# A change to a kernel

A Trainium2 kernel in Tile for eight cores. Each change is traced through the code before it is run; then its result is given, and at the end why.

## The inputs

From the reference program:

~~~python
D_MODEL = 1024
BATCH = 1
SEQ = 1024
DEPTH = 1
HEAD_DIM = 64
A_GROUPS = 12
A_WIDTH = A_GROUPS * HEAD_DIM
A_CHUNK = 128
B_BLOCKS = 12
B_WIDTH = 768
B_BLOCK_DIM = B_WIDTH // B_BLOCKS
B_CONV = 4
RG_C = 8.0
C_HEADS = 12
C_WIDTH = C_HEADS * HEAD_DIM
C_CONFIGS = ((128, 1), (512, 4), (2048, 16))
ATT_BLOCK = 128
N_BUCKETS = 32
MAX_DISTANCE = 2048
N_BRANCH = 3
D_FF = 2816
FFN_CONV = 3
EPS = 1e-6
NEG_INF = -1e30
IN_COLS = 2 * A_WIDTH + 2 * B_WIDTH + 3 * C_WIDTH + N_BRANCH * D_MODEL
kernel_name = "hybrid_gated_parallel_mixers"
_first_inputs = setup_float32
~~~

The reference program's inputs, by name, type and shape, before any split over the cores:

~~~text
x: bfloat16 [1, 1024, 1024]
c: bfloat16 [1, 1024]
w_ada: bfloat16 [1, 1024, 6144]
b_ada: bfloat16 [1, 6144]
norm1: bfloat16 [1, 1024]
w_in: bfloat16 [1, 1024, 8448]
a_ln: bfloat16 [1, 768]
a_ws: bfloat16 [1, 12, 128, 128]
a_bs: bfloat16 [1, 12, 128]
b_conv_w: bfloat16 [1, 4, 768]
b_conv_b: bfloat16 [1, 768]
b_wa: bfloat16 [1, 12, 64, 64]
b_ba: bfloat16 [1, 768]
b_wx: bfloat16 [1, 12, 64, 64]
b_bx: bfloat16 [1, 768]
b_lam: bfloat16 [1, 768]
rel_table: bfloat16 [32, 12]
p_a: bfloat16 [1, 768, 1024]
p_b: bfloat16 [1, 768, 1024]
p_c: bfloat16 [1, 768, 1024]
w_out: bfloat16 [1, 1024, 1024]
norm2: bfloat16 [1, 1024]
f_wgate: bfloat16 [1, 1024, 2816]
f_wup: bfloat16 [1, 1024, 2816]
f_conv_w: bfloat16 [1, 3, 2816]
f_conv_b: bfloat16 [1, 2816]
f_wdown: bfloat16 [1, 2816, 1024]
final_norm: bfloat16 [1024]
~~~

## The kernel

This version passes the check below.

~~~python
import math
import numpy as np
import ml_dtypes
import concourse.bass as bass
from concourse import mybir
BF = mybir.dt.bfloat16
F32 = mybir.dt.float32
AF = mybir.ActivationFunctionType
OP = mybir.AluOpType
C8 = ("core_a", "core_b", "hbm")
GROUPS = [list(range(8))]
EPS = 1e-6
U_LEN = 1152
def input_shard_spec():
    return {
        "x": (None, C8, None),
        "f_wgate": (None, None, C8),
        "f_wup": (None, None, C8),
        "f_conv_w": (None, None, C8),
        "f_conv_b": (None, C8),
    }
def _bucket(dist):
    max_exact = 16
    d = np.maximum(dist, 1).astype(np.float32)
    large = max_exact + (np.log(d / max_exact) / np.log(2048 / max_exact) * 16).astype(np.int32)
    large = np.minimum(large, 31)
    return np.where(dist < max_exact, dist, large).astype(np.int32)
def _consts():
    bf = ml_dtypes.bfloat16
    y = np.arange(U_LEN)
    d = 1023 - y
    c = ((d >= 0) & (d <= 128)).astype(int) + ((d >= 0) & (d <= 512) & (d % 4 == 0)) + ((d >= 0) & (d % 16 == 0))
    b = _bucket(np.maximum(d, 0))
    oh = np.zeros((128, U_LEN), np.float32)
    ok = c > 0
    oh[b[ok], y[ok]] = 1.0
    lc = np.where(ok, np.log(np.maximum(c, 1)), 0.0).astype(np.float32)
    hi = lc.astype(bf).astype(np.float32)
    mid = (lc - hi).astype(bf).astype(np.float32)
    lo = (lc - hi - mid).astype(bf).astype(np.float32)
    oh[32], oh[33], oh[34] = hi, mid, lo
    oh[35] = np.where(ok, 0.0, -1e30)
    ident = np.eye(128, dtype=np.float32)
    tri = np.triu(np.ones((128, 128), np.float32))
    ind = np.zeros((128, 768), np.float32)
    for g in range(12):
        ind[g, g * 64:(g + 1) * 64] = 1.0
    ones = np.ones((128, 128), np.float32)
    main = np.concatenate([ident, tri, ones, ident[::-1]], axis=1).astype(bf)
    side = np.concatenate([oh, ind], axis=1)[:36].astype(bf)
    return main, side
def kernel(tc, ins, outs):
    nc = tc.nc
    main_c, side_c = _consts()
    main_d = nc.inline_tensor(main_c, name="main_tab")
    side_d = nc.inline_tensor(side_c, name="side_tab")
    u_d = nc.dram_tensor("u_scratch", [2, U_LEN], F32)
    g2_d = nc.dram_tensor("g2_scratch", [1024], F32)
    x = ins["x"]
    out = outs[0]
    w_in = ins["w_in"][0].rearrange("(k p) n -> p k n", p=128)
    w_ada = ins["w_ada"][0].rearrange("(p j) n -> p j n", j=8)
    g = nc.gpsimd
    sy = nc.sync
    def after(dma, on):
        tc.add_manual_dep(dma.ins, on.ins.name, mybir.DependencyInfo(mybir.DependencyClass.Sync, mybir.DependencyReason.DATA), reason="hold back")
        return dma
    def bcast(dst, src, name, **pat):
        with tc.collective(replica_groups=GROUPS, shared_outs=[dst], sems=1, stream=name) as cc:
            (recv,) = cc.sems
            n = cc.remote_dma_broadcast_einops(dst, src, remote_sem=recv, **pat)
            cc.wait_inc(recv, n, acquire=[dst])
            return cc.last_trigger
    def a2a(dst, src, name):
        pat = "R p S f -> S p R f" if len(dst.shape) == 3 else "R p S b f -> S p R b f"
        return bcast(dst, src, name, rearrange=pat)
    def ag(dst, src, name):
        pat = "R p f -> S p R f" if len(dst.shape) == 3 else "R p b f -> S p R b f"
        return bcast(dst, src, name, repeat=pat)
    with tc.sbuf_pool(name="pers", bufs=1) as pers, \
            tc.psum_pool(name="ps_mm", bufs=2) as psm, \
            tc.psum_pool(name="ps_s", bufs=2) as pss, \
            tc.psum_pool(name="ps_t", bufs=2) as pst, \
            tc.manual_schedule(engines={mybir.EngineType.PE, mybir.EngineType.Activation, mybir.EngineType.DVE, mybir.EngineType.SP}):
        def mm_tile(shape=(128, 512), dt=F32):
            return psm.tile(list(shape), dt, name="mm", tag="mm")
        def big_tile(shape, dt=F32):
            return pss.tile(list(shape), dt, name="sps", tag="s")
        def t_tile(shape, dt=F32):
            return pst.tile(list(shape), dt, name="tps", tag="t")
        xo = pers.tile([128, 1024], BF, name="xo")
        sy.dma_start(xo[:], x[0, :, :])
        con = pers.tile([128, 512], BF, name="con")
        sy.dma_start(con[:], main_d[:, :])
        cT = pers.tile([128, 8], BF, name="cT")
        nc.scalar.dma_start(cT[:], ins["c"][:, :].rearrange("o (p j) -> p (o j)", j=8))
        ident, tri, ones, flip = (con[:, i * 128:(i + 1) * 128] for i in range(4))
        vra = pers.tile([32, 128], BF, name="vra")
        vr = pers.tile([32, 128], BF, name="vr")
        nc.vector.memset(vra[:], 0.0)
        nc.vector.memset(vr[:], 0.0)
        nc.scalar.dma_start(vra[0:8, :], ins["norm1"][0].rearrange("(k p) -> k p", p=128))
        pidS = nc.sync.partition_id()
        hpS = pidS % 6
        bs = pers.tile([12, 128], BF, name="bs")
        vr2 = pers.tile([4, 384], BF, name="vr2")
        nc.vector.memset(vr2[:], 0.0)
        ind = pers.tile([12, 768], BF, name="ind")
        g.dma_start(vr2[0:3, 0:352], ins["f_conv_w"][0])
        g.dma_start(vr2[3:4, 0:352], ins["f_conv_b"][:, :])
        g.dma_start(vr[8:16, :], ins["norm2"][0].rearrange("(k p) -> k p", p=128))
        mhalf = pers.tile([128, 8], F32, name="mhalf")
        nc.vector.memset(mhalf[:], -0.5)
        epsc = pers.tile([128, 1], F32, name="epsc")
        nc.vector.memset(epsc[:], EPS)
        vca = pers.tile([128, 32], F32, name="vca")
        vc = pers.tile([128, 32], F32, name="vc")
        vf = pers.tile([128, 3, 4], F32, name="vf")
        adaL = pers.tile([128, 6], F32, name="adaL")
        ada1 = pers.tile([128, 8, 2], F32, name="ada1")
        ada2 = pers.tile([128, 8, 4], F32, name="ada2")
        adaf = ada2[:].rearrange("p r i -> p (r i)")
        G1, SH2, SC2, G2 = (adaf[:, 8 * i:8 * i + 8] for i in range(4))
        SH1, SC1 = (ada1[:].rearrange("p r i -> p (r i)")[:, 8 * i:8 * i + 8] for i in range(2))
        s1 = pers.tile([128, 8], F32, name="s1")
        s2 = pers.tile([128, 8], F32, name="s2")
        g1h = pers.tile([128, 8], F32, name="g1h")
        sp4 = pers.tile([128, 2], F32, name="sp4")
        hb = pers.tile([128, 2], F32, name="hb")
        xTo = pers.tile([128, 8, 128], F32, name="xTo")
        identf = pers.tile([128, 128], F32, name="identf")
        wsT = pers.tile([128, 12, 128], BF, name="wsT")
        BB = pers.tile([128, 2, 1024], F32, name="BB", tag="BB")
        relx = pers.tile([36, 2], BF, name="relx")
        wab = pers.tile([128, 2, 128], BF, name="wab")
        aln = pers.tile([128, 768], BF, name="aln")
        fnb = pers.tile([128, 1024], BF, name="fnb")
        qz = pers.tile([128, 2, 1024], BF, name="qz", tag="QZ")
        wp = pers.tile([128, 3, 6, 1024], BF, name="wp", tag="A")
        wo = pers.tile([128, 8, 1024], BF, name="wo", tag="WO")
        wg = pers.tile([128, 8, 352], BF, name="wg")
        wu = pers.tile([128, 8, 352], BF, name="wu")
        adst = pers.tile([128, 8, 192], BF, name="adst")
        gdst = pers.tile([128, 8, 3, 128], BF, name="gdst")
        gflat = gdst[:].rearrange("p r j t -> p (r j) t")
        bdst = pers.tile([128, 8, 128], BF, name="bdst")
        cdst = pers.tile([128, 8, 128], BF, name="cdst")
        tr = pers.tile([128, 2, 1024], F32, name="tr", tag="TM")
        vln = pers.tile([128, 768], BF, name="vln")
        oa = pers.tile([128, 768], BF, name="oa")
        oT = pers.tile([128, 2, 6, 128], BF, name="oT")
        st6 = pers.tile([128, 2, 6], F32, name="st6")
        mv = pers.tile([128, 2], F32, name="mv")
        ra = pers.tile([128, 1], F32, name="ra")
        x0 = pers.tile([128, 1], F32, name="x0")
        nc.vector.memset(relx[:], 1.0)
        nc.vector.memset(wab[:], 0.0)
        nc.vector.memset(qz[64:128, 0, :], 0.0)
        nc.vector.memset(qz[0:64, 1, :], 0.0)
        with tc.sbuf_pool(name="ph1", bufs=1) as ph1:
            xnT = ph1.tile([128, 8, 1024], BF, name="xnT")
            wB = [ph1.tile([128, 8, 128], BF, name=f"wB{j}", tag=f"wB{j}") for j in range(4)]
            wT = ph1.tile([128, 8, 320], BF, name="wT")
            wG = ph1.tile([128, 8, 384], BF, name="wG")
            wsn = ph1.tile([128, 12, 128], BF, name="wsn")
            cond = ph1.tile([128, 8], BF, name="cond")
            with tc.sbuf_pool(name="ph0", bufs=1) as ph0:
                wada = ph0.tile([128, 8, 256], BF, name="wada")
                sy.dma_start(wada[:], w_ada[:, :, bass.ds(pidS * 256, 256)])
                xA = [ph0.tile([128, 8, 4, 128], BF, name=f"xA{i}") for i in range(2)]
                def load_b(j):
                    return sy.dma_start(wB[j][:], w_in[:, :, bass.ds(hpS * 128 + 1536 + 768 * j, 128)])
                sy.dma_start(vra[8:10, :], ins["b_ada"][:, bass.ds(pidS * 256, 256)].rearrange("o (s c) -> (o s) c", c=128))
                load_b(0)
                sy.dma_start(vr[22:26, :], ins["b_conv_w"][0, :, bass.ds(hpS * 128, 128)])
                for i, nm in enumerate(("b_conv_b", "b_ba", "b_bx", "b_lam")):
                    sy.dma_start(vr[26 + i:27 + i, :], ins[nm][:, bass.ds(hpS * 128, 128)])
                sy.dma_start(vr[18:22, :], ins["b_ada"][:, bass.ds(pidS * 512 + 2048, 512)].rearrange("o (s c) -> (o s) c", c=128))
                sy.dma_start(relx[0:32, :], ins["rel_table"][:, bass.ds(hpS * 2, 2)])
                for w, nm in enumerate(("b_wa", "b_wx")):
                    for j in range(2):
                        sy.dma_start(wab[64 * j:64 * j + 64, w, 64 * j:64 * j + 64],
                                     ins[nm][0, bass.ds(hpS * 2 + j, 1), :, :].rearrange("o i j -> i (o j)"))
                nc.scalar.preload_act_table_set("natural_log_exp_and_others")
                junk = ph0.tile([128, 1024], BF, name="junk")
                ssq = ph0.tile([128, 4], F32, name="ssq")
                nc.scalar.activation(junk[:, 0:512], xo[:, 0:512], AF.Square, accum_out=ssq[:, 0:1])
                nc.vector.scalar_tensor_tensor(junk[:, 512:], xo[:, 512:], 1.0, xo[:, 512:], op0=OP.mult, op1=OP.mult, accum_out=ssq[:, 1:2])
                nc.vector.tensor_tensor(ssq[:, 2:3], ssq[:, 0:1], ssq[:, 1:2], op=OP.add)
                nc.scalar.activation(ssq[:, 3:4], ssq[:, 2:3], AF.Ln, bias=epsc[:], scale=1.0 / 1024)
                nc.scalar.activation(ssq[:, 3:4], ssq[:, 3:4], AF.Exp, scale=-0.5)
                th = ph0.tile([128, 8], F32, name="th")
                nc.vector.tensor_scalar(th[:], cT[:], -80.0, None, op0=OP.max)
                nc.scalar.activation(th[:], th[:], AF.Exp, scale=-1.0)
                xs = ph0.tile([128, 1024], BF, name="xs")
                nc.vector.tensor_scalar(xs[:], xo[:], ssq[:, 3:4], None, op0=OP.mult)
                nc.vector.tensor_scalar(th[:], th[:], 1.0, None, op0=OP.add)
                nc.vector.reciprocal(th[:], th[:])
                nc.vector.tensor_tensor(cond[:], cT[:], th[:], op=OP.mult)
                xT = ph0.tile([128, 8, 128], BF, name="xT")
                tps = t_tile((128, 8, 128), BF)
                trig = []
                for hf in range(2):
                    sl = slice(4 * hf, 4 * hf + 4)
                    for k in range(4 * hf, 4 * hf + 4):
                        nc.tensor.transpose(tps[:, k, :], xs[:, k * 128:(k + 1) * 128], ident)
                    if hf == 0:
                        nc.vector.tensor_copy(xT[:, sl, :], tps[:, sl, :])
                    else:
                        nc.scalar.activation(xT[:, sl, :], tps[:, sl, :], AF.Copy)
                    trig.append(ag(xA[hf][:], xT[:, sl, :], f"X{hf}"))
                    if hf == 0:
                        vps = mm_tile((128, 32), BF)
                        nc.tensor.transpose(vps[:], vra[:], ident[0:32, 0:32])
                        nc.vector.tensor_copy(vca[:], vps[:])
                        aps = mm_tile((128, 8))
                        for s in range(2):
                            for j in range(8):
                                nc.tensor.matmul(aps[:, s:s + 1], lhsT=wada[:, j, s * 128:(s + 1) * 128], rhs=cond[:, j:j + 1], start=j == 0, stop=j == 7)
                        nc.vector.tensor_tensor(adaL[:, 0:2], aps[:, 0:2], vca[:, 8:10], op=OP.add)
                        ag(ada1[:], adaL[:, 0:2], "ada1")
                ps = big_tile((128, 1024), BF)
                for k in range(8):
                    nc.tensor.transpose(ps[:, k * 128:(k + 1) * 128], xo[:, k * 128:(k + 1) * 128], ident)
                nc.scalar.activation(xTo[:].rearrange("p k t -> p (k t)"), ps[:], AF.Copy)
                nc.vector.scalar_tensor_tensor(s1[:], SC1, 1.0, vca[:, 0:8], op0=OP.add, op1=OP.mult)
                last = trig[1]
                side = ph0.tile([36, U_LEN], BF, name="side")
                after(load_b(2), last)
                after(sy.dma_start(side[:], side_d[:, 0:U_LEN]), last)
                after(load_b(3), last)
                after(load_b(1), last)
                for i, col in enumerate((pidS * 96, pidS * 96 + 768)):
                    after(sy.dma_start(wT[:, :, 96 * i:96 * i + 96], w_in[:, :, bass.ds(col, 96)]), last)
                after(sy.dma_start(wT[:, :, 192:320], w_in[:, :, bass.ds(hpS * 128 + 4608, 128)]), last)
                def wpart(b, hf):
                    nm = ("p_a", "p_b", "p_c")[b]
                    return lambda: sy.dma_start(wp[:, b, 3 * hf:3 * hf + 3], ins[nm][0].rearrange("(k p) n -> p k n", p=128)[:, 3 * hf:3 * hf + 3])
                def wopart(hf):
                    return lambda: sy.dma_start(wo[:, 4 * hf:4 * hf + 4], ins["w_out"][0].rearrange("(k p) n -> p k n", p=128)[:, 4 * hf:4 * hf + 4])
                wada2 = []
                def load_ada2():
                    for j in range(4):
                        wada2.append(ph1.tile([128, 2, 512], BF, name=f"wadb{j}", tag=f"wB{j}"))
                        d = sy.dma_start(wada2[j][:], w_ada[:, 2 * j:2 * j + 2, bass.ds(pidS * 512 + 2048, 512)])
                    return d
                after(sy.dma_start(bs[:], ins["a_bs"][0]), last)
                after(sy.dma_start(ind[:], side_d[0:12, U_LEN:]), last)
                loads = [
                    lambda: sy.dma_start(wG[:], w_in[:, :, bass.ds(pidS * 384 + 5376, 384)]),
                    lambda: sy.dma_start(wsn[:], ins["a_ws"][0].rearrange("g t s -> t g s")),
                    load_ada2,
                    lambda: sy.dma_start(aln[:], ins["a_ln"][0:1, :].broadcast_to([128, 768])),
                ] + [wpart(b, hf) for b in range(3) for hf in range(2)] + [wopart(0), wopart(1)] + [
                    lambda: sy.dma_start(wg[:], ins["f_wgate"][0].rearrange("(k p) n -> p k n", p=128)),
                    lambda: sy.dma_start(wu[:], ins["f_wup"][0].rearrange("(k p) n -> p k n", p=128)),
                    lambda: sy.dma_start(fnb[:], ins["final_norm"][:].unsqueeze(0).broadcast_to([128, 1024])),
                ]
                def more(inst, n=1):
                    for _ in range(n):
                        if loads:
                            after(loads.pop(0)(), inst)
                def modulate(k):
                    src = xA[k // 4][:, :, k % 4, :]
                    dst = xnT[:, k, :].rearrange("p (r t) -> p r t", t=128)
                    if k % 4 == 2:
                        nc.scalar.activation(dst, src, AF.Identity, bias=SH1[:, k:k + 1], scale=s1[:, k:k + 1])
                    else:
                        nc.vector.tensor_scalar(dst, src, s1[:, k:k + 1], SH1[:, k:k + 1], op0=OP.mult, op1=OP.add)
                mx = ph1
                def proj(w, n):
                    ps = mm_tile()
                    for k in range(8):
                        nc.tensor.matmul(ps[:], lhsT=w[:, k, :], rhs=xnT[:, k, n * 512:(n + 1) * 512], start=k == 0, stop=k == 7)
                    return ps
                xp = mx.tile([128, 3 + 1024], BF, name="xp")
                nc.vector.memset(xp[:, 0:3], 0.0)
                bps = [mm_tile() for n in range(2)]
                for hf in range(2):
                    for k in range(4 * hf, 4 * hf + 4):
                        modulate(k)
                    for n in range(2):
                        for k in range(4 * hf, 4 * hf + 4):
                            nc.tensor.matmul(bps[n][:], lhsT=wB[0][:, k, :], rhs=xnT[:, k, n * 512:(n + 1) * 512], start=k == 0, stop=k == 7)
                vps = t_tile((128, 32), BF)
                nc.tensor.transpose(vps[:], vr[:], ident[0:32, 0:32])
                nc.vector.tensor_copy(vc[:], vps[:])
                ps = t_tile((128, 12), BF)
                for t in range(3):
                    nc.tensor.transpose(ps[:, 4 * t:4 * t + 4], vr2[:, t * 128:(t + 1) * 128], ident[0:4, 0:4])
                nc.vector.tensor_copy(vf[:].rearrange("p t j -> p (t j)"), ps[:])
                nc.vector.tensor_copy(identf[:], ident)
                lm = ph0.tile([128, 4], F32, name="lm")
                nc.vector.tensor_scalar(lm[:, 0:1], vc[:, 29:30], -1.0, 0.0, op0=OP.mult, op1=OP.max)
                nc.vector.scalar_tensor_tensor(lm[:, 1:2], lm[:, 0:1], 2.0, vc[:, 29:30], op0=OP.mult, op1=OP.add)
                nc.scalar.activation(lm[:, 2:3], lm[:, 1:2], AF.Exp, scale=-1.0)
                nc.scalar.activation(lm[:, 3:4], lm[:, 2:3], AF.Ln, bias=1.0)
                nc.vector.tensor_tensor(lm[:, 0:1], lm[:, 0:1], lm[:, 3:4], op=OP.add)
                nc.vector.tensor_scalar(sp4[:, 0:1], lm[:, 0:1], 4.0, None, op0=OP.mult)
                nc.vector.tensor_scalar(sp4[:, 1:2], lm[:, 0:1], -4.0, None, op0=OP.mult)
                nc.vector.tensor_scalar(hb[:], vc[:, 27:29], 0.5, None, op0=OP.mult)
                nc.scalar.preload_act_table_set("exp_and_others")
                for n in range(2):
                    nc.scalar.activation(xp[:, 3 + n * 512:3 + (n + 1) * 512], bps[n][:], AF.Copy)
                us = ph0.tile([2, U_LEN], F32, name="us")
                for n in range(3):
                    ups = t_tile((2, 384))
                    nc.tensor.matmul(ups[:], lhsT=relx[:], rhs=side[:, n * 384:(n + 1) * 384], start=True, stop=True)
                    nc.vector.tensor_scalar(us[:, n * 384:(n + 1) * 384], ups[:], -1.0, None, op0=OP.mult)
                g.dma_start(u_d[:, :], us[:])
                for h in range(2):
                    g.dma_start(BB[:, h, :], bass.AP(u_d, h * U_LEN, [[1, 128], [1, 1024]]))
            with tc.sbuf_pool(name="mix", bufs=1, reuse_waits="tile") as mx:
                xb = mx.tile([128, 1024], BF, name="xb")
                c1 = mx.tile([128, 1024], F32, name="c1")
                av = mx.tile([128, 1024], F32, name="av")
                c2, xi = tr[:, 0, :], tr[:, 1, :]
                kT = mx.tile([128, 1024], BF, name="kT")
                gb = mx.tile([128, 1024], BF, name="gb")
                asrc = mx.tile([128, 8, 192], BF, name="asrc")
                vv = mx.tile([128, 8, 2, 65], BF, name="vv")
                bsrc = mx.tile([128, 8, 128], BF, name="bsrc")
                csrc = mx.tile([128, 8, 128], BF, name="csrc")
                gsrc = mx.tile([128, 8, 3, 128], BF, name="gsrc")
                nc.vector.memset(vv[:, :, :, 64:65], 1.0)
                nc.vector.tensor_scalar(c1[:], xp[:, 3:1027], vc[:, 25:26], vc[:, 26:27], op0=OP.mult, op1=OP.add)
                nc.vector.scalar_tensor_tensor(c1[:], xp[:, 2:1026], vc[:, 24:25], c1[:], op0=OP.mult, op1=OP.add)
                for n in range(2):
                    ps = proj(wB[2], n)
                    sl = slice(n * 512, (n + 1) * 512)
                    for h in range(2):
                        r_ = slice(64 * h, 64 * h + 64)
                        dst = qz[r_, h, sl].rearrange("p (b t) -> p b t", t=128)[:, :, ::-1]
                        src = ps[r_, :].rearrange("p (b t) -> p b t", t=128)
                        nc.scalar.activation(dst, src, AF.Copy, scale=-0.125)
                nc.vector.scalar_tensor_tensor(c1[:], xp[:, 1:1025], vc[:, 23:24], c1[:], op0=OP.mult, op1=OP.add)
                nc.vector.scalar_tensor_tensor(xb[:], xp[:, 0:1024], vc[:, 22:23], c1[:], op0=OP.mult, op1=OP.add)
                for n in range(2):
                    ps = proj(wB[3], n)
                    i_ = nc.scalar.activation(kT[:, n * 512:(n + 1) * 512], ps[:], AF.Copy)
                    more(i_)
                for w in range(2):
                    for n in range(2):
                        ps = t_tile((128, 512))
                        nc.tensor.matmul(ps[:], lhsT=wab[:, w, :], rhs=xb[:, n * 512:(n + 1) * 512], start=True, stop=True)
                        nc.scalar.activation(tr[:, w, n * 512:(n + 1) * 512], ps[:], AF.Tanh, bias=hb[:, w:w + 1], scale=0.5)
                def gate(b, n, chunk):
                    ps = mm_tile()
                    for k in range(8):
                        nc.tensor.matmul(ps[:], lhsT=wG[:, k, b * 128:(b + 1) * 128], rhs=xnT[:, k, n * 512:(n + 1) * 512], start=k == 0, stop=k == 7)
                        if chunk and k % 2 == 1 and k < 7:
                            yield .53
                    more(nc.scalar.activation(gsrc[:, 4 * n:4 * n + 4, b, :], ps[:].rearrange("p (s t) -> p s t", t=128), AF.Tanh, scale=0.5))
                    yield .53
                nc.scalar.activation(av[:], tr[:, 0, :], AF.Exp, bias=sp4[:, 1:2], scale=sp4[:, 1:2])
                nc.scalar.activation(c2, tr[:, 0, :], AF.Tanh, bias=sp4[:, 0:1], scale=sp4[:, 0:1])
                nc.vector.scalar_tensor_tensor(xi, tr[:, 1, :], 1.0, xb[:], op0=OP.add, op1=OP.mult)
                nc.vector.tensor_tensor(c1[:], av[:], av[:], op=OP.mult)
                nc.vector.scalar_tensor_tensor(c1[:], c1[:], 1.0, c2, op0=OP.add, op1=OP.mult)
                for n in range(2):
                    list(gate(0, n, False))
                nc.scalar.activation(c1[:], c1[:], AF.Sqrt)
                nc.vector.tensor_copy(x0[:], xi[:, 0:1])
                nc.vector.scalar_tensor_tensor(xi, c1[:], 0.5, xi, op0=OP.mult, op1=OP.mult)
                nc.vector.tensor_scalar(xi[:, 0:1], x0[:], 0.5, None, op0=OP.mult)
                nc.vector.tensor_tensor_scan(c1[:], av[:], xi, 0.0, op0=OP.mult, op1=OP.add)
                for n in range(2):
                    ps = proj(wB[1], n)
                    i_ = nc.scalar.activation(gb[:, n * 512:(n + 1) * 512], ps[:], AF.Gelu_apprx_tanh)
                    more(i_)
                nc.vector.tensor_tensor(bsrc[:].rearrange("p s t -> p (s t)"), c1[:], gb[:], op=OP.mult)
                a2a(bdst[:], bsrc[:], "B")
                for t in range(8):
                    ps = mm_tile((128, 320))
                    for k in range(8):
                        nc.tensor.matmul(ps[:], lhsT=xnT[:, k, t * 128:(t + 1) * 128], rhs=wT[:, k, :], start=k == 0, stop=k == 7)
                    i_ = nc.scalar.activation(asrc[:, t, :], ps[:, 0:192], AF.Gelu_apprx_tanh)
                    nc.scalar.activation(vv[:, t, :, 0:64], ps[:, 192:320].rearrange("p (h e) -> p h e", h=2), AF.Copy)
                    if t in (0, 3, 6):
                        more(i_)
                a2a(adst[:], asrc[:], "A")
                SP_, PB, PT, ST, OPS = {}, {}, {}, {}, {}
                at = tc.sbuf_pool(name="att", bufs=2)
                with at as at:
                    def S(qb):
                        w = (qb + 1) * 128
                        for h in range(2):
                            sps = SP_[h] = big_tile((128, 1024))
                            for n in range(0, w, 512):
                                e = min(n + 512, w)
                                nc.tensor.matmul(sps[:, n:e], lhsT=qz[:, h, qb * 128:(qb + 1) * 128], rhs=kT[:, n:e], start=True, stop=True)
                    SBT = {}
                    def TT(qb, h):
                        w = (qb + 1) * 128
                        if h == 0:
                            ST[qb] = at.tile([128, 4], F32, name="st")
                        sb = SBT[h] = at.tile([128, 1024], F32, name="sb")
                        nc.vector.tensor_tensor_reduce(sb[:, 0:w], SP_[h][:, 0:w], BB[:, h, 896 - qb * 128:1024], 1.0, 3e38, OP.add, OP.min, ST[qb][:, h:h + 1])
                    def E(qb, h):
                        w = (qb + 1) * 128
                        pb = PB[h] = at.tile([128, 1024], BF, name=f"pb{h}", bufs=1)
                        return nc.scalar.activation(pb[:, 0:w], SBT[h][:, 0:w], AF.Exp, bias=ST[qb][:, h:h + 1], scale=-1.0)
                    def T(qb, h):
                        w = (qb + 1) * 128
                        tps = t_tile((128, 1024), BF)
                        for kb in range(qb + 1):
                            nc.tensor.transpose(tps[:, kb * 128:(kb + 1) * 128], PB[h][:, kb * 128:(kb + 1) * 128], ident)
                        pt = PT[h] = at.tile([128, 1024], BF, name=f"pt{h}", bufs=1)
                        if h == 0:
                            nc.scalar.activation(pt[:, 0:w], tps[:, 0:w], AF.Copy)
                        else:
                            nc.vector.tensor_copy(pt[:, 0:w], tps[:, 0:w])
                    def PV(qb):
                        ops = t_tile((128, 2, 65))
                        for h in range(2):
                            for kb in range(qb + 1):
                                nc.tensor.matmul(ops[:, h, :], lhsT=PT[h][:, kb * 128:(kb + 1) * 128], rhs=vv[:, kb, h, :], start=kb == 0, stop=kb == qb)
                        nc.vector.reciprocal(ST[qb][:, 2:4], ops[:, :, 64])
                        nc.vector.tensor_tensor(csrc[:, qb, :].rearrange("p (h e) -> p h e", h=2), ops[:, :, 0:64],
                                                ST[qb][:, 2:4].unsqueeze(2).broadcast_to([128, 2, 64]), op=OP.mult)
                    tm2 = []
                    def filler():
                        for n in range(2):
                            yield from gate(1, n, True)
                        for i in range(2):
                            nc.vector.bn_stats(st6[:, i, :], adst[:, 4 * i:4 * i + 4, 96:192])
                        nc.vector.bn_aggr(mv[:], st6[:].rearrange("p a b -> p (a b)"))
                        nc.vector.tensor_scalar(ra[:], mv[:, 1:2], EPS, None, op0=OP.add)
                        g.tensor_tensor(ra[:], ra[:], mhalf[:, 0:1], op=OP.pow)
                        nc.vector.tensor_scalar(vln[:].rearrange("p (r c) -> p r c", c=96), adst[:, :, 96:192], mv[:, 0:1], ra[:], op0=OP.subtract, op1=OP.mult)
                        nc.vector.tensor_tensor(vln[:], vln[:], aln[:], op=OP.mult)
                        for n in range(2):
                            yield from gate(2, n, True)
                        a2a(gdst[:], gsrc[:], "G")
                        for q in range(2):
                            ps = mm_tile((128, 768), BF)
                            for i in range(6):
                                nc.tensor.transpose(ps[:, i * 128:(i + 1) * 128], wsn[:, q * 6 + i, :], ident)
                            nc.vector.tensor_tensor(wsT[:, q * 6:q * 6 + 6, :], ps[:].rearrange("p (g t) -> p g t", t=128),
                                                    tri.unsqueeze(1).broadcast_to([128, 6, 128]), op=OP.mult)
                            yield .4
                        aps2 = mm_tile((128, 8))
                        for s in range(4):
                            for j in range(8):
                                nc.tensor.matmul(aps2[:, s:s + 1], lhsT=wada2[j // 2][:, j % 2, s * 128:(s + 1) * 128], rhs=cond[:, j:j + 1], start=j == 0, stop=j == 7)
                        nc.vector.tensor_tensor(adaL[:, 2:6], aps2[:, 0:4], vc[:, 18:22], op=OP.add)
                        ag(ada2[:], adaL[:, 2:6], "ada2")
                        g.dma_start(g2_d[:].rearrange("(k p) -> p k", p=128), G2)
                        yield .8
                        for i in range(2):
                            ps = mm_tile((128, 384))
                            nc.tensor.matmul(ps[:], lhsT=bs[:], rhs=ind[:, i * 384:(i + 1) * 384], start=True, stop=False)
                            for gg in range(6):
                                gi = i * 6 + gg
                                nc.tensor.matmul(ps[:, gg * 64:(gg + 1) * 64], lhsT=wsT[:, gi, :], rhs=vln[:, gi * 64:(gi + 1) * 64], start=False, stop=gg == 5)
                            nc.vector.tensor_tensor(oa[:, i * 384:(i + 1) * 384].rearrange("p (r c) -> p r c", c=96), ps[:].rearrange("p (r c) -> p r c", c=96), adst[:, 4 * i:4 * i + 4, 0:96], op=OP.mult)
                            yield .5
                        to_channels(0, lambda j: oa[:, j * 128:(j + 1) * 128], ident)
                        yield .5
                        mgt = pers.tile([128, 2, 8, 128], F32, name="mgt", tag="TM")
                        tm2.append(mgt)
                        for b in range(2):
                            src = oT[:, 0] if b == 0 else bdst[:]
                            for c in range(4):
                                sl = slice(2 * c, 2 * c + 2)
                                ps = mm_tile((128, 2, 128))
                                for m in range(2):
                                    for k in range(6):
                                        nc.tensor.matmul(ps[:, m, :], lhsT=wp[:, b, k, (2 * c + m) * 128:(2 * c + m + 1) * 128], rhs=src[:, k, :], start=k == 0, stop=k == 5)
                                nc.vector.scalar_tensor_tensor(mgt[:, b, sl, :], gflat[:, 8 * b + 2 * c:8 * b + 2 * c + 2, :], 1.0, ps[:], op0=OP.add, op1=OP.mult)
                                if b > 0:
                                    g.tensor_tensor(mgt[:, 0, sl, :], mgt[:, 0, sl, :], mgt[:, 1, sl, :], op=OP.add)
                                yield .8
                    def to_channels(i, src, perm):
                        ps = mm_tile((128, 768), BF)
                        for j in range(6):
                            nc.tensor.transpose(ps[:, j * 128:(j + 1) * 128], src(j), perm)
                        nc.vector.tensor_copy(oT[:, i].rearrange("p k t -> p (k t)"), ps[:])
                        return oT[:, i]
                    fl = filler()
                    def fill(us):
                        while us > 0:
                            c = next(fl, None)
                            if c is None:
                                return
                            us -= c
                    order = [7, 6, 5, 4, 0, 3, 1, 2]
                    S(7)
                    TT(7, 0)
                    TT(7, 1)
                    fill(1.0)
                    E(7, 0)
                    E(7, 1)
                    quota = [2.6, 2.6, 2.4, 2.2, 1.6, 1.6, 1.6, 1.6]
                    for i, qb in enumerate(order):
                        nx = order[i + 1] if i < 7 else None
                        if nx is not None:
                            S(nx)
                            TT(nx, 0)
                        fill(quota[i] * .5)
                        T(qb, 0)
                        T(qb, 1)
                        if nx is not None:
                            TT(nx, 1)
                            E(nx, 0)
                        fill(quota[i] * .25)
                        if nx is not None:
                            E(nx, 1)
                        fill(quota[i] * .25)
                        PV(qb)
                    a2a(cdst[:], csrc[:], "C")
                    fill(99)
                    mgt = tm2[0]
                    while loads:
                        more(last)
        with tc.sbuf_pool(name="ph2", bufs=1, reuse_waits="tile") as p2:
            mg = mgt[:, 0]
            tm = mgt[:, 1]
            mgb = p2.tile([128, 8, 128], BF, name="mgb")
            nc.vector.tensor_scalar(g1h[:], G1, 0.5, None, op0=OP.mult)
            nc.vector.scalar_tensor_tensor(s2[:], SC2, 1.0, vc[:, 8:16], op0=OP.add, op1=OP.mult)
            src = to_channels(1, lambda j: cdst[:, j, :], flip)
            def ctile(c):
                return (mm_tile if c % 2 == 0 else t_tile)((128, 2, 128))
            for c in range(4):
                ps = ctile(c)
                sl = slice(2 * c, 2 * c + 2)
                for m in range(2):
                    for k in range(6):
                        nc.tensor.matmul(ps[:, m, :], lhsT=wp[:, 2, k, (2 * c + m) * 128:(2 * c + m + 1) * 128], rhs=src[:, k, :], start=k == 0, stop=k == 5)
                nc.vector.scalar_tensor_tensor(tm[:, sl, :], gflat[:, 16 + 2 * c:18 + 2 * c, :], 1.0, ps[:], op0=OP.add, op1=OP.mult)
                nc.vector.tensor_tensor(mgb[:, sl, :], mg[:, sl, :], tm[:, sl, :], op=OP.add)
            x1s = pers.tile([128, 2, 1024], F32, name="x1s", tag="BB")
            x1T = x1s[:, 0].rearrange("p (k t) -> p k t", t=128)
            sq = p2.tile([128, 8, 128], BF, name="sq")
            warm = p2.tile([128, 2], F32, name="warm")
            nc.scalar.activation(warm[:, 0:1], g1h[:, 0:1], AF.Abs)
            nc.scalar.activation(warm[:, 1:2], warm[:, 0:1], AF.Sqrt)
            for c in range(4):
                ps = ctile(c)
                for m in range(2):
                    mm = 2 * c + m
                    for k in range(8):
                        nc.tensor.matmul(ps[:, m, :], lhsT=wo[:, k, mm * 128:(mm + 1) * 128], rhs=mgb[:, k, :], start=k == 0, stop=k == 7)
                for m in range(2):
                    mm = 2 * c + m
                    nc.vector.scalar_tensor_tensor(x1T[:, mm, :], ps[:, m, :], g1h[:, mm:mm + 1], xTo[:, mm, :], op0=OP.mult, op1=OP.add)
                nc.scalar.activation(sq[:, 2 * c:2 * c + 2, :], x1T[:, 2 * c:2 * c + 2, :], AF.Square)
            ps = mm_tile((128, 128))
            for k in range(8):
                nc.tensor.matmul(ps[:], lhsT=ones, rhs=sq[:, k, :], start=k == 0, stop=k == 7)
            r2 = p2.tile([128, 128], F32, name="r2")
            nc.scalar.activation(r2[:], ps[:], AF.Sqrt, bias=epsc[:], scale=1.0 / 1024)
            nc.vector.reciprocal(r2[:], r2[:])
            nc.scalar.activation(warm[:, 0:1], warm[:, 1:2], AF.Gelu_apprx_tanh)
            xn2s = p2.tile([128, 8, 128], BF, name="xn2s")
            xn2 = [pers.tile([128, 8, 4, 128], BF, name="xn2a", tag="WO"), p2.tile([128, 8, 4, 128], BF, name="xn2b")]
            g2b = pers.tile([128, 1024], F32, name="g2b", tag="QZ")
            g.dma_start(g2b[:], g2_d[:].unsqueeze(0).broadcast_to([128, 1024]))
            x1 = x1s[:, 1]
            for hf in range(2):
                ps = t_tile((128, 512))
                for m in range(4):
                    nc.tensor.transpose(ps[:, m * 128:(m + 1) * 128], x1T[:, hf * 4 + m, :], identf[:])
                nc.scalar.activation(x1[:, hf * 512:(hf + 1) * 512], ps[:], AF.Copy)
            for hf in range(2):
                sl = slice(4 * hf, 4 * hf + 4)
                nc.vector.tensor_tensor(tm[:, sl, :], x1T[:, sl, :], r2[:].unsqueeze(1).broadcast_to([128, 4, 128]), op=OP.mult)
                for k in range(4 * hf, 4 * hf + 4):
                    if k % 2 == 0:
                        nc.scalar.activation(xn2s[:, k, :], tm[:, k, :], AF.Identity, bias=SH2[:, k:k + 1], scale=s2[:, k:k + 1])
                    else:
                        nc.vector.tensor_scalar(xn2s[:, k, :], tm[:, k, :], s2[:, k:k + 1], SH2[:, k:k + 1], op0=OP.mult, op1=OP.add)
                trx = ag(xn2[hf][:], xn2s[:, sl, :], f"Y{hf}")
            wd = p2.tile([128, 3, 8, 1024], BF, name="wd")
            wdr = ins["f_wdown"][0].rearrange("(r c) n -> c r n", r=8)
            for t, pw in enumerate((128, 128, 96)):
                for q in range(2):
                    after(sy.dma_start(wd[0:pw, t, 4 * q:4 * q + 4], wdr[t * 128:t * 128 + pw, 4 * q:4 * q + 4]), trx)
            with tc.sbuf_pool(name="ffn", bufs=2) as fp:
                hdst = []
                for t, pw in enumerate((128, 128, 96)):
                    gp = fp.tile([128, 2 + 1024], BF, name="gp")
                    hs = p2.tile([128, 8, 128], BF, name=f"hs{t}")
                    hd = p2.tile([128, 8, 128], BF, name=f"hd{t}")
                    hdst.append(hd)
                    if pw < 128:
                        nc.gpsimd.memset(hs[96:128], 0.0)
                    nc.vector.memset(gp[:, 0:2], 0.0)
                    for n in range(2):
                        sl = slice(n * 512, (n + 1) * 512)
                        pgu = [mm_tile(), big_tile((128, 512))]
                        for wi, wt in enumerate((wg, wu)):
                            for k in range(8):
                                nc.tensor.matmul(pgu[wi][0:pw, :], lhsT=wt[:, k, t * 128:t * 128 + pw], rhs=xn2[k // 4][:, 4 * n:4 * n + 4, k % 4, :], start=k == 0, stop=k == 7)
                            if wi == 0:
                                nc.scalar.activation(gp[0:pw, 2 + n * 512:2 + (n + 1) * 512], pgu[0][0:pw, :], AF.Copy)
                        cv = fp.tile([128, 512], F32, name="cv")
                        ge = fp.tile([128, 512], BF, name="ge")
                        nc.vector.tensor_scalar(cv[0:pw, :], gp[0:pw, 2 + n * 512:514 + n * 512], vf[0:pw, t, 2:3], None, op0=OP.mult)
                        nc.vector.scalar_tensor_tensor(cv[0:pw, :], gp[0:pw, 1 + n * 512:513 + n * 512], vf[0:pw, t, 1:2], cv[0:pw, :], op0=OP.mult, op1=OP.add)
                        nc.vector.scalar_tensor_tensor(cv[0:pw, :], gp[0:pw, n * 512:512 + n * 512], vf[0:pw, t, 0:1], cv[0:pw, :], op0=OP.mult, op1=OP.add)
                        nc.scalar.activation(ge[0:pw, :], cv[0:pw, :], AF.Gelu_apprx_tanh, bias=vf[0:pw, t, 3:4])
                        nc.vector.tensor_tensor(hs[0:pw, 4 * n:4 * n + 4, :].rearrange("p s t -> p (s t)"), ge[0:pw, :], pgu[1][0:pw, :], op=OP.mult)
                    a2a(hd[:], hs[:], f"H{t}")
                yps = [t_tile((128, 512)) for n in range(2)]
                for t, pw in enumerate((128, 128, 96)):
                    for n in range(2):
                        for r in range(8):
                            nc.tensor.matmul(yps[n][:], lhsT=hdst[t][0:pw, r, :], rhs=wd[0:pw, t, r, n * 512:(n + 1) * 512], start=t == 0 and r == 0, stop=t == 2 and r == 7)
                x2 = tm[:].rearrange("p k t -> p (k t)")
                sqj = mg[:, 0:4, :].rearrange("p k t -> p (k t)")
                sf = p2.tile([128, 4], F32, name="sf")
                for n in range(2):
                    sl = slice(n * 512, (n + 1) * 512)
                    nc.vector.tensor_tensor(x2[:, sl], yps[n][:], g2b[:, sl], op=OP.mult)
                    nc.vector.tensor_tensor(x2[:, sl], x2[:, sl], x1[:, sl], op=OP.add)
                    nc.scalar.activation(sqj, x2[:, sl], AF.Square, accum_out=sf[:, n:n + 1])
                nc.vector.tensor_scalar(sf[:, 2:3], sf[:, 0:1], sf[:, 1:2], 1.0 / 1024, op0=OP.add, op1=OP.mult)
                nc.vector.tensor_scalar(sf[:, 2:3], sf[:, 2:3], EPS, None, op0=OP.add)
                g.tensor_tensor(sf[:, 3:4], sf[:, 2:3], mhalf[:, 0:1], op=OP.pow)
                yo = p2.tile([128, 1024], BF, name="yo")
                fin = pers.tile([128, 8, 1024], BF, name="fin", tag="A")
                for n in range(2):
                    sl = slice(n * 512, (n + 1) * 512)
                    nc.vector.scalar_tensor_tensor(yo[:, sl], x2[:, sl], sf[:, 3:4], fnb[:, sl], op0=OP.mult, op1=OP.mult)
                ag(fin[:], yo[:], "F")
                sy.dma_start(out=out[0].rearrange("(r p) d -> p r d", p=128), in_=fin[:])
~~~

## The check

Each version is built for the chip and then run in the instruction-level simulator with its race detector on. The run must end, and the outputs must be finite and agree with the reference within bounds. A version can fail by a data race, a semaphore race, a deadlock, NaN or inf, wrong values, a read of memory that it has not written, or a refusal by the build. The simulator fills memory that was never written with NaN and refuses most reads of bytes that still belong to an earlier tile. Tile gives a tile its slot at its first write; tiles of one tag take their slots in the order in which the code first writes them, while other ready work may be reordered; a deadlock over slots is found when the kernel is built. The race detector takes semaphore waits and drains, with what follows from them, as order. Queue order serves between TensorE's matmuls and transposes, except in the row-tile case below; on another engine it does not order a compute instruction's write after an earlier compute instruction's read, whatever the distance. It also counts as data races, when nothing orders them, two engines on one PSUM bank and 32-partition quadrant, reads included; two matmuls from different row tiles of one tiling mode into one bank and quadrant; and two Pool instructions in which different Q7 cores both read or both write the same 16 partitions, the cores being counted from each operand's start partition. A wait on an engine's compute instruction covers its earlier compute instructions. Most reads of SBUF or PSUM bytes last written under another tensor's name are refused, padding included.

## Change 1, to the kernel above

~~~diff
--- before.py
+++ after.py
@@ -140,9 +140,6 @@
         wo = pers.tile([128, 8, 1024], BF, name="wo", tag="WO")
         wg = pers.tile([128, 8, 352], BF, name="wg")
         wu = pers.tile([128, 8, 352], BF, name="wu")
-        adst = pers.tile([128, 8, 192], BF, name="adst")
-        gdst = pers.tile([128, 8, 3, 128], BF, name="gdst")
-        gflat = gdst[:].rearrange("p r j t -> p (r j) t")
         bdst = pers.tile([128, 8, 128], BF, name="bdst")
         cdst = pers.tile([128, 8, 128], BF, name="cdst")
         tr = pers.tile([128, 2, 1024], F32, name="tr", tag="TM")
@@ -225,8 +222,8 @@
                 nc.scalar.activation(xTo[:].rearrange("p k t -> p (k t)"), ps[:], AF.Copy)
                 nc.vector.scalar_tensor_tensor(s1[:], SC1, 1.0, vca[:, 0:8], op0=OP.add, op1=OP.mult)
                 last = trig[1]
-                side = ph0.tile([36, U_LEN], BF, name="side")
-                after(load_b(2), last)
+                side = pers.tile([36, U_LEN], BF, name="side", tag="AD")
+                after(load_b(2), trig[0])
                 after(sy.dma_start(side[:], side_d[:, 0:U_LEN]), last)
                 after(load_b(3), last)
                 after(load_b(1), last)
@@ -267,6 +264,7 @@
                         nc.scalar.activation(dst, src, AF.Identity, bias=SH1[:, k:k + 1], scale=s1[:, k:k + 1])
                     else:
                         nc.vector.tensor_scalar(dst, src, s1[:, k:k + 1], SH1[:, k:k + 1], op0=OP.mult, op1=OP.add)
+                us = pers.tile([2, U_LEN], F32, name="us", tag="GD")
                 mx = ph1
                 def proj(w, n):
                     ps = mm_tile()
@@ -277,19 +275,22 @@
                 nc.vector.memset(xp[:, 0:3], 0.0)
                 bps = [mm_tile() for n in range(2)]
                 for hf in range(2):
+                    if hf == 1:
+                        vps = t_tile((128, 32), BF)
+                        nc.tensor.transpose(vps[:], vr[:], ident[0:32, 0:32])
+                        nc.vector.tensor_copy(vc[:], vps[:])
+                        ps = t_tile((128, 12), BF)
+                        for t in range(3):
+                            nc.tensor.transpose(ps[:, 4 * t:4 * t + 4], vr2[:, t * 128:(t + 1) * 128], ident[0:4, 0:4])
+                        nc.vector.tensor_copy(vf[:].rearrange("p t j -> p (t j)"), ps[:])
+                        nc.vector.tensor_copy(identf[:], ident)
                     for k in range(4 * hf, 4 * hf + 4):
                         modulate(k)
                     for n in range(2):
                         for k in range(4 * hf, 4 * hf + 4):
                             nc.tensor.matmul(bps[n][:], lhsT=wB[0][:, k, :], rhs=xnT[:, k, n * 512:(n + 1) * 512], start=k == 0, stop=k == 7)
-                vps = t_tile((128, 32), BF)
-                nc.tensor.transpose(vps[:], vr[:], ident[0:32, 0:32])
-                nc.vector.tensor_copy(vc[:], vps[:])
-                ps = t_tile((128, 12), BF)
-                for t in range(3):
-                    nc.tensor.transpose(ps[:, 4 * t:4 * t + 4], vr2[:, t * 128:(t + 1) * 128], ident[0:4, 0:4])
-                nc.vector.tensor_copy(vf[:].rearrange("p t j -> p (t j)"), ps[:])
-                nc.vector.tensor_copy(identf[:], ident)
+                for n in range(2):
+                    nc.scalar.activation(xp[:, 3 + n * 512:3 + (n + 1) * 512], bps[n][:], AF.Copy)
                 lm = ph0.tile([128, 4], F32, name="lm")
                 nc.vector.tensor_scalar(lm[:, 0:1], vc[:, 29:30], -1.0, 0.0, op0=OP.mult, op1=OP.max)
                 nc.vector.scalar_tensor_tensor(lm[:, 1:2], lm[:, 0:1], 2.0, vc[:, 29:30], op0=OP.mult, op1=OP.add)
@@ -300,16 +301,6 @@
                 nc.vector.tensor_scalar(sp4[:, 1:2], lm[:, 0:1], -4.0, None, op0=OP.mult)
                 nc.vector.tensor_scalar(hb[:], vc[:, 27:29], 0.5, None, op0=OP.mult)
                 nc.scalar.preload_act_table_set("exp_and_others")
-                for n in range(2):
-                    nc.scalar.activation(xp[:, 3 + n * 512:3 + (n + 1) * 512], bps[n][:], AF.Copy)
-                us = ph0.tile([2, U_LEN], F32, name="us")
-                for n in range(3):
-                    ups = t_tile((2, 384))
-                    nc.tensor.matmul(ups[:], lhsT=relx[:], rhs=side[:, n * 384:(n + 1) * 384], start=True, stop=True)
-                    nc.vector.tensor_scalar(us[:, n * 384:(n + 1) * 384], ups[:], -1.0, None, op0=OP.mult)
-                g.dma_start(u_d[:, :], us[:])
-                for h in range(2):
-                    g.dma_start(BB[:, h, :], bass.AP(u_d, h * U_LEN, [[1, 128], [1, 1024]]))
             with tc.sbuf_pool(name="mix", bufs=1, reuse_waits="tile") as mx:
                 xb = mx.tile([128, 1024], BF, name="xb")
                 c1 = mx.tile([128, 1024], F32, name="c1")
@@ -325,6 +316,8 @@
                 nc.vector.memset(vv[:, :, :, 64:65], 1.0)
                 nc.vector.tensor_scalar(c1[:], xp[:, 3:1027], vc[:, 25:26], vc[:, 26:27], op0=OP.mult, op1=OP.add)
                 nc.vector.scalar_tensor_tensor(c1[:], xp[:, 2:1026], vc[:, 24:25], c1[:], op0=OP.mult, op1=OP.add)
+                nc.vector.scalar_tensor_tensor(c1[:], xp[:, 1:1025], vc[:, 23:24], c1[:], op0=OP.mult, op1=OP.add)
+                nc.vector.scalar_tensor_tensor(xb[:], xp[:, 0:1024], vc[:, 22:23], c1[:], op0=OP.mult, op1=OP.add)
                 for n in range(2):
                     ps = proj(wB[2], n)
                     sl = slice(n * 512, (n + 1) * 512)
@@ -333,17 +326,28 @@
                         dst = qz[r_, h, sl].rearrange("p (b t) -> p b t", t=128)[:, :, ::-1]
                         src = ps[r_, :].rearrange("p (b t) -> p b t", t=128)
                         nc.scalar.activation(dst, src, AF.Copy, scale=-0.125)
-                nc.vector.scalar_tensor_tensor(c1[:], xp[:, 1:1025], vc[:, 23:24], c1[:], op0=OP.mult, op1=OP.add)
-                nc.vector.scalar_tensor_tensor(xb[:], xp[:, 0:1024], vc[:, 22:23], c1[:], op0=OP.mult, op1=OP.add)
-                for n in range(2):
-                    ps = proj(wB[3], n)
-                    i_ = nc.scalar.activation(kT[:, n * 512:(n + 1) * 512], ps[:], AF.Copy)
-                    more(i_)
                 for w in range(2):
                     for n in range(2):
                         ps = t_tile((128, 512))
                         nc.tensor.matmul(ps[:], lhsT=wab[:, w, :], rhs=xb[:, n * 512:(n + 1) * 512], start=True, stop=True)
                         nc.scalar.activation(tr[:, w, n * 512:(n + 1) * 512], ps[:], AF.Tanh, bias=hb[:, w:w + 1], scale=0.5)
+                nc.scalar.activation(av[:], tr[:, 0, :], AF.Exp, bias=sp4[:, 1:2], scale=sp4[:, 1:2])
+                nc.scalar.activation(c2, tr[:, 0, :], AF.Tanh, bias=sp4[:, 0:1], scale=sp4[:, 0:1])
+                nc.scalar.preload_act_table_set("sqrt_and_others")
+                nc.vector.scalar_tensor_tensor(xi, tr[:, 1, :], 1.0, xb[:], op0=OP.add, op1=OP.mult)
+                nc.vector.tensor_tensor(c1[:], av[:], av[:], op=OP.mult)
+                nc.vector.scalar_tensor_tensor(c1[:], c1[:], 1.0, c2, op0=OP.add, op1=OP.mult)
+                for n in range(2):
+                    ps = proj(wB[3], n)
+                    i_ = nc.scalar.activation(kT[:, n * 512:(n + 1) * 512], ps[:], AF.Copy)
+                    more(i_)
+                for n in range(3):
+                    ups = t_tile((2, 384))
+                    nc.tensor.matmul(ups[:], lhsT=relx[:], rhs=side[:, n * 384:(n + 1) * 384], start=True, stop=True)
+                    nc.vector.tensor_scalar(us[:, n * 384:(n + 1) * 384], ups[:], -1.0, None, op0=OP.mult)
+                g.dma_start(u_d[:, :], us[:])
+                for h in range(2):
+                    g.dma_start(BB[:, h, :], bass.AP(u_d, h * U_LEN, [[1, 128], [1, 1024]]))
                 def gate(b, n, chunk):
                     ps = mm_tile()
                     for k in range(8):
@@ -352,14 +356,12 @@
                             yield .53
                     more(nc.scalar.activation(gsrc[:, 4 * n:4 * n + 4, b, :], ps[:].rearrange("p (s t) -> p s t", t=128), AF.Tanh, scale=0.5))
                     yield .53
-                nc.scalar.activation(av[:], tr[:, 0, :], AF.Exp, bias=sp4[:, 1:2], scale=sp4[:, 1:2])
-                nc.scalar.activation(c2, tr[:, 0, :], AF.Tanh, bias=sp4[:, 0:1], scale=sp4[:, 0:1])
-                nc.vector.scalar_tensor_tensor(xi, tr[:, 1, :], 1.0, xb[:], op0=OP.add, op1=OP.mult)
-                nc.vector.tensor_tensor(c1[:], av[:], av[:], op=OP.mult)
-                nc.vector.scalar_tensor_tensor(c1[:], c1[:], 1.0, c2, op0=OP.add, op1=OP.mult)
-                for n in range(2):
-                    list(gate(0, n, False))
                 nc.scalar.activation(c1[:], c1[:], AF.Sqrt)
+                nc.scalar.preload_act_table_set("gelu_apprx_tanh_and_others")
+                adst = pers.tile([128, 8, 192], BF, name="adst", tag="AD")
+                gdst = pers.tile([128, 8, 3, 128], BF, name="gdst", tag="GD")
+                gflat = gdst[:].rearrange("p r j t -> p (r j) t")
+                list(gate(0, 0, False))
                 nc.vector.tensor_copy(x0[:], xi[:, 0:1])
                 nc.vector.scalar_tensor_tensor(xi, c1[:], 0.5, xi, op0=OP.mult, op1=OP.mult)
                 nc.vector.tensor_scalar(xi[:, 0:1], x0[:], 0.5, None, op0=OP.mult)
@@ -420,6 +422,7 @@
                                                 ST[qb][:, 2:4].unsqueeze(2).broadcast_to([128, 2, 64]), op=OP.mult)
                     tm2 = []
                     def filler():
+                        yield from gate(0, 1, True)
                         for n in range(2):
                             yield from gate(1, n, True)
                         for i in range(2):
@@ -491,17 +494,17 @@
                     fill(1.0)
                     E(7, 0)
                     E(7, 1)
-                    quota = [2.6, 2.6, 2.4, 2.2, 1.6, 1.6, 1.6, 1.6]
+                    quota = [2.6, 2.6, 2.4, 2.2, 2.2, 2.2, 2.2, 2.2]
                     for i, qb in enumerate(order):
                         nx = order[i + 1] if i < 7 else None
                         if nx is not None:
                             S(nx)
                             TT(nx, 0)
+                            TT(nx, 1)
                         fill(quota[i] * .5)
                         T(qb, 0)
                         T(qb, 1)
                         if nx is not None:
-                            TT(nx, 1)
                             E(nx, 0)
                         fill(quota[i] * .25)
                         if nx is not None:
~~~

### Trace

1. Hunks in order.
 - `adst`, `gdst`, `gflat` leave the early block of `pers`.
 - `side` moves from `ph0` to `pers`, tag `AD`. `load_b(2)` is held on `trig[0]` instead of `last`.
 - `us` moves from `ph0` to `pers`, tag `GD`.
 - The `vr`/`vr2` transposes and the `identf` copy go between the two halves of the `bps` loop (tag `t`). The `xp` copies come earlier, and the `us`/`u_d`/`BB` block leaves `ph0`.
 - In `mix`, the last two convolution steps precede the `wB[2]` projections, the gate arithmetic precedes `wB[3]`, and the `us`/`BB` block follows `wB[3]`. A `sqrt_and_others` preload is added.
 - A `gelu_apprx_tanh_and_others` preload follows Sqrt. `adst` and `gdst` are made there with tags `AD` and `GD`. Only `gate(0, 0)` remains there.
 - `gate(0, 1)` enters `filler`, the quotas rise, and `TT(nx, 1)` moves up beside `TT(nx, 0)`.

2. Space. `AD` holds max(36-row `side` 1152·2 = 2304, `adst` 8·192·2 = 3072) bytes per partition. `GD` holds max(`us` 1152·4 = 4608, `gdst` 8·3·128·2 = 6144). `pers` therefore needs what it needed before, and `ph0` loses two tiles. No growth.

3. Names and scope. `adst`, `gdst` and `gflat` are bound in `kernel` before `a2a(adst[:], ...)`, before `filler` is first advanced, and before the `gflat` reads in `ph2`. The `us` argument of `fill(us)` is local to it. `side` and `us` are used after `ph0` closes, and both now live in `pers`, which is still open.

4. Slot `AD`: can a peer's write of `adst` land while `side` is still read here? The readers of `side` are the three `ups` matmuls, issued before the `asrc` loop and `a2a(adst[:], asrc[:], "A")`. The destination is declared in `shared_outs=[dst]`, and a collective's ready signals, for which its peers wait, belong to the tile it receives. That tile obtains its slot only after the release of `side`, which depends on all of its accessors. A peer therefore waits for this core's matmuls. `side` is written first and `adst` second, in code order.

5. Slot `GD`: `us` is written by DVE in thirds and read by `g.dma_start(u_d[:, :], us[:])`; `gdst` is first written by collective "G" much later, in `filler`. The same release covers the DMA read, whose completion is a semaphore. All eight sources write `gdst` as [128, 8, 3, 128] from `gsrc`, so no bytes of `us` remain to be read under `gdst`. `adst` is likewise wholly written.

6. Transposes inside the `bps` loop. The two `bps` tiles hold both `mm` slots through both halves; do the new tiles need one? They are `t_tile`, so no. A transpose clears written-bits only in its own bank, and `bps` accumulation is in other banks. PE order: half-0 matmuls (k = 0..3), `vr` transpose, three `vr2` transposes, half-1 matmuls (k = 4..7, stop at 7). DVE copies `vc`, `vf`, `identf`, then modulates k = 4, 5, 7. The transposes need only `vr` and `vr2` loads issued earlier on SP, ACT and Pool; nothing waits in a circle.

7. ACT after that: `xp` copies wait for the stop matmuls, then the `lm` Exp and Ln, then the preload. `xp[:, 0:3]` is still zeroed by DVE. Copy is a filler function of every set, by the Trainium skill's page on activation LUTs, so the order does not matter to results.

8. `mix` start. `c1` gets taps 25 (with bias 26), 24, 23, and `xb` gets 22: same arithmetic. `wab` matmuls read `xb`; Tanh writes `tr[:, 0]` and `tr[:, 1]`. Exp to `av` reads `tr[:, 0]` before the in-place Tanh to `c2`, as before. `c1 = av*av` comes after `xb` read `c1`. Tile places the waits.

9. Deadlock among the moved pieces? PE: `wB[2]` ×2, `wab` ×4, `wB[3]` ×2, `ups` ×3. The third `ups` needs the first `ups` slot freed by DVE, which stands behind the `c1` line needing `c2`; ACT makes `c2` before the `kT` copies, needing only the `wab` results. `kT` copies need PE work that precedes `ups`. No cycle. Each half `BB[:, h]` is complete before `TT(7, h)` by its DMA dependency.

10. Loads. Calls to `more`: `kT` two (`wG`, `wsn`), `gate(0, 0)` one (`load_ada2`), `gb` two (`aln`, wp 0), t = 0, 3, 6 three, in all 8. `gate(0, 1)` adds one and gates 1 and 2 add four, making 13 of 15, the old total. `load_ada2` is issued before `proj(wB[1])` in code, so SP waits for that reader; does that projection need anything later on SP? `wB[1]` and `wT` were issued far earlier and `wG` is two loads ahead of it, so the wait ends. All six `wp` parts are issued before `filler` reaches the merge.

11. `gsrc`. Branch 0, s = 4..7, is now written in `filler` as its first work. `a2a(gdst[:], gsrc[:], "G")` follows gates 1 and 2 in the same generator, so all 24 blocks are written. The filler costs about 2.12 µs more, quotas rise by 2.4, and `fill(99)` drains the rest.

12. Tables. Is Tanh safe after the gelu preload? A pass puts in the needed load before an activation, so a missing function is not the risk. `sqrt_and_others` is a listed set. The other name is not printed in that list in full; the Trainium skill names a separate gelu_apprx_tanh set without its suffix. Whether the builder accepts the string is not settled by the printed lines, and remains a small risk.

13. Attention order. `sb` has two slots: 7h0, 7h1, then 6h0, 6h1. `TT(6, 1)` reuses the slot of 7h1, whose reader `E(7, 1)` is issued before the loop. In a middle trip (qb = 4, nx = 0), `E(4, 0)` and `E(4, 1)` were issued in the trip before. In the last, nx is None and no TT runs. `SBT[1]` is overwritten only after `E(qb, 1)` used it.

14. Could DVE block there? `TT(nx, 1)` waits on `S(nx)` and on `E(qb, 1)`; `S(nx)` waits for `TT(qb, 0)` and `TT(qb, 1)`, both earlier. `T` comes later and needs only `PB` from those E calls. `st` alternates between two slots, and `ST[qb]` is last read in `PV(qb)` before the slot is wanted again. `pb0` with one buffer is rewritten by `E(nx, 0)` after `T(qb, 0)`. Closed.

15. `after(load_b(2), trig[0])` merely releases a first load sooner; `wB[2]` has no earlier user.

16. Weighing. No ordering, space or value fault was found. The riskiest new access is the remote write of `gdst` into the slot of `us`, closed by `shared_outs=[dst]` with the ready signal behind the release. The residue is the unlisted table-set name, a possible build refusal. The forecast is a pass.

Verdict before the run: it passes the check (chance of passing: 80 in 100).

### Result

The version passed the check.

## Why change 1 passed

A near version was refused by the build:

~~~text
ValueError: Not enough space for pool "att" with 16.0625 kb per partition, max_allocated=0 in MemoryType.SB. There was 11.53125 kb per partition left
Pool allocated at kernel.py:440
~~~

From that version to this one:

~~~diff
--- before.py
+++ after.py
@@ -141,7 +141,4 @@
         wg = pers.tile([128, 8, 352], BF, name="wg")
         wu = pers.tile([128, 8, 352], BF, name="wu")
-        adst = pers.tile([128, 8, 192], BF, name="adst")
-        gdst = pers.tile([128, 8, 3, 128], BF, name="gdst")
-        gflat = gdst[:].rearrange("p r j t -> p (r j) t")
         bdst = pers.tile([128, 8, 128], BF, name="bdst")
         cdst = pers.tile([128, 8, 128], BF, name="cdst")
@@ -226,5 +223,5 @@
                 nc.vector.scalar_tensor_tensor(s1[:], SC1, 1.0, vca[:, 0:8], op0=OP.add, op1=OP.mult)
                 last = trig[1]
-                side = ph1.tile([36, U_LEN], BF, name="side")
+                side = pers.tile([36, U_LEN], BF, name="side", tag="AD")
                 after(load_b(2), trig[0])
                 after(sy.dma_start(side[:], side_d[:, 0:U_LEN]), last)
@@ -268,5 +265,5 @@
                     else:
                         nc.vector.tensor_scalar(dst, src, s1[:, k:k + 1], SH1[:, k:k + 1], op0=OP.mult, op1=OP.add)
-                us = ph1.tile([2, U_LEN], F32, name="us")
+                us = pers.tile([2, U_LEN], F32, name="us", tag="GD")
                 mx = ph1
                 def proj(w, n):
@@ -362,4 +359,7 @@
                 nc.scalar.activation(c1[:], c1[:], AF.Sqrt)
                 nc.scalar.preload_act_table_set("gelu_apprx_tanh_and_others")
+                adst = pers.tile([128, 8, 192], BF, name="adst", tag="AD")
+                gdst = pers.tile([128, 8, 3, 128], BF, name="gdst", tag="GD")
+                gflat = gdst[:].rearrange("p r j t -> p (r j) t")
                 list(gate(0, 0, False))
                 nc.vector.tensor_copy(x0[:], xi[:, 0:1])
~~~

The change puts `side` and `us` beside later tenants: `side` shares tag `AD` with `adst`, and `us` shares `GD` with `gdst`. Per partition `side` takes 1152·2 = 2304 bytes against 3072 for `adst`, and `us` 4608 against 6144 for `gdst`. The slots are sized to the larger, so `pers` does not grow.

The near version kept `adst` and `gdst` whole in `pers` and put `side` and `us` in `ph1`, which stays open around `mix` and `att`. That added 2304 + 4608 = 6912 bytes (6.75 KiB) while `att` was allocated.

`att` needs 16.0625 KiB: `sb` 2·4096, `pb0`, `pb1`, `pt0`, `pt1` 2048 each, and two small `st` slots. Only 11.53125 KiB was left. Without the 6.75 KiB, 18.28125 KiB remains, enough by 2.21875 KiB. The rule is in the message: a pool must fit what is left per partition. The original had both tiles in `ph0`, closed before `mix`.

Sharing is sound because the old tenants finish first. The `ups` matmuls read `side`, and `g.dma_start(u_d[:, :], us[:])` reads `us`, before collectives A and G fill `adst` and `gdst`. `shared_outs=[dst]` names the receiving tile, and `adst` and `gdst` are wholly written. The run ended with no race reported; the chip was not run.

The trace in hindsight. The forecast was right. Step 2 decided it: 3072 + 6144 bytes in `pers` as before, and nothing added to a pool open around `att`. Steps 4 and 5 close the slot reuse; step 4's claim that the ready signal waits for the old tile's release rests partly on unseen builder behaviour.

Step 6 is false in "loads issued earlier on SP, ACT and Pool": `vr` is loaded by `sy` and `g`, `vr2` by `g`; ACT's early DMAs fill only `cT` and `vra`. Its "need only" also omits `con`, which supplies `ident`. The "only" of steps 9 and 14 is loose in the same way: `c2` also reads `sp4`, and `T` also needs `ident`, a slot of tag `t` and its `pt` slot; none of these waits closes a circle.

Recounted and true: 2.12, 2.4, 24 blocks, 13 of 15 loads. The result settles step 12's doubt: the builder accepts `gelu_apprx_tanh_and_others`.

To carry over. When a scratch tile is moved to a later use, check every later pool that is opened while the tile's own pool stays open, and add its bytes there; sharing a tag with a larger tile first written after its last read adds none, provided the later writer waits for that read.
